# Ordering between the token-table scatters and the two list loads that read the table back

A Trainium2 kernel in Tile, reviewed for correctness before it was run.

## The reference

~~~python
import jax, jax.numpy as jnp
from jax import lax
import numpy as np
D_MODEL = 1024
BATCH = 1
SEQ = 1024
DEPTH = 1
D_MIX = D_MODEL
HG_WIDTH = D_MIX // 2
HG_HEADS = 4
HG_DK = HG_WIDTH // HG_HEADS
HG_DV = HG_WIDTH // HG_HEADS
HG_CHUNK = 64
POOL_WIDTH = D_MIX - HG_WIDTH
POOL_WINDOWS = (2, 4, 8, 16)
POOL_GROUPS = len(POOL_WINDOWS)
POOL_CG = POOL_WIDTH // POOL_GROUPS
IN_COLS = 4 * HG_WIDTH + POOL_WIDTH
N_EXPERTS = 64
TOP_K = 8
N_GROUP = 8
TOPK_GROUP = 4
D_EXPERT = 256
ROUTED_SCALE = 2.5
MOE_BLOCK = 128
LN_EPS = 1e-5
RMS_EPS = 1e-6
DEEPNORM_ALPHA = (2 * DEPTH) ** 0.25
DEEPNORM_BETA = (8 * DEPTH) ** -0.25
kernel_name = "hymba_hgrn2_pool_moe_deepnorm"
def layer_norm(x, g, b):
    xf = x.astype(jnp.float32)
    mu = xf.mean(-1, keepdims=True)
    var = jnp.square(xf - mu).mean(-1, keepdims=True)
    return ((xf - mu) * lax.rsqrt(var + LN_EPS) * g + b).astype(x.dtype)
def hgrn2_chunked(q, k, v, logf):
    B, S, H, DK = q.shape
    DV = v.shape[-1]
    NC = S // HG_CHUNK
    def to_chunks(t):
        return t.reshape(B, NC, HG_CHUNK, H, t.shape[-1]).transpose(1, 0, 3, 2, 4)
    qc, kc, vc, fc = (to_chunks(t) for t in (q, k, v, logf))
    causal = jnp.tril(jnp.ones((HG_CHUNK, HG_CHUNK), dtype=bool))[:, :, None]
    def step(state, inp):
        qb, kb, vb, fb = inp
        b = jnp.cumsum(fb, axis=2)
        o_inter = jnp.einsum('bhtk,bhkv->bhtv', qb * jnp.exp(b), state)
        diff = b[:, :, :, None, :] - b[:, :, None, :, :]
        decay = jnp.where(causal, jnp.exp(jnp.minimum(diff, 0.0)), 0.0)
        scores = jnp.einsum('bhtk,bhsk,bhtsk->bhts', qb, kb, decay)
        o_intra = jnp.einsum('bhts,bhsv->bhtv', scores, vb)
        b_last = b[:, :, -1:, :]
        k_dec = kb * jnp.exp(b_last - b)
        new_state = jnp.exp(b_last[:, :, 0, :])[..., None] * state + jnp.einsum('bhsk,bhsv->bhkv', k_dec, vb)
        return new_state, o_inter + o_intra
    s0 = jnp.zeros((B, H, DK, DV), jnp.float32)
    _, oc = lax.scan(step, s0, (qc, kc, vc, fc))
    return oc.transpose(1, 0, 3, 2, 4).reshape(B, S, H, DV)
def multiscale_pool(u, w_pool, pool_scale):
    B, S = u.shape[0], u.shape[1]
    uf = u.astype(jnp.float32)
    c = jnp.cumsum(uf, axis=1)
    pos = jnp.arange(1, S + 1, dtype=jnp.float32)
    outs = []
    for gi, w in enumerate(POOL_WINDOWS):
        cg = c[:, :, gi]
        prev = jnp.pad(cg, ((0, 0), (w, 0), (0, 0)))[:, :S]
        cnt = jnp.minimum(pos, float(w))[None, :, None]
        outs.append((cg - prev) / cnt - uf[:, :, gi])
    p = jnp.stack(outs, axis=2)
    p = jnp.einsum('bsgc,gcd->bsgd', p, w_pool.astype(jnp.float32))
    return (p.reshape(B, S, -1) * pool_scale).astype(u.dtype)
def hybrid_mixer(h, lb, w_in, hg_norm_g, w_pool, pool_scale, w_out):
    B, S, _ = h.shape
    proj = h @ w_in
    q, f_pre, i_v, g_out, u = jnp.split(proj, [HG_WIDTH, 2 * HG_WIDTH, 3 * HG_WIDTH, 4 * HG_WIDTH], axis=-1)
    f = lb + (1.0 - lb) * jax.nn.sigmoid(f_pre.astype(jnp.float32))
    k = 1.0 - f
    logf = jnp.log(f)
    qh = jax.nn.silu(q.astype(jnp.float32))
    shp = (B, S, HG_HEADS, HG_DK)
    o = hgrn2_chunked(qh.reshape(shp), k.reshape(shp), i_v.astype(jnp.float32).reshape(B, S, HG_HEADS, HG_DV), logf.reshape(shp))
    o = o * lax.rsqrt(jnp.mean(jnp.square(o), axis=-1, keepdims=True) + RMS_EPS)
    o = o.reshape(B, S, HG_WIDTH) * hg_norm_g * jax.nn.silu(g_out.astype(jnp.float32))
    p = multiscale_pool(u.reshape(B, S, POOL_GROUPS, POOL_CG), w_pool, pool_scale)
    mix = jnp.concatenate([o.astype(h.dtype), p], axis=-1)
    return mix @ w_out
def moe_ffn(h, w_router, router_bias, w_gate, w_up, w_down, ws_gate, ws_up, ws_down):
    B, S, D = h.shape
    T = B * S
    A = T * TOP_K
    NB = -(-(A + N_EXPERTS * (MOE_BLOCK - 1)) // MOE_BLOCK)
    xt = h.reshape(T, D)
    scores = jax.nn.sigmoid((xt @ w_router).astype(jnp.float32))
    sel = scores + router_bias.astype(jnp.float32)
    grp = sel.reshape(T, N_GROUP, N_EXPERTS // N_GROUP)
    grp_score = lax.top_k(grp, 2)[0].sum(-1)
    _, gidx = lax.top_k(grp_score, TOPK_GROUP)
    gmask = jax.nn.one_hot(gidx, N_GROUP, dtype=jnp.int32).sum(1) > 0
    emask = jnp.repeat(gmask, N_EXPERTS // N_GROUP, axis=1)
    _, eidx = lax.top_k(jnp.where(emask, sel, -jnp.inf), TOP_K)
    wts = jnp.take_along_axis(scores, eidx, axis=-1)
    wts = wts / wts.sum(-1, keepdims=True) * ROUTED_SCALE
    flat_e = eidx.reshape(A).astype(jnp.int32)
    flat_tok = jnp.repeat(jnp.arange(T, dtype=jnp.int32), TOP_K)
    flat_w = wts.reshape(A)
    order = jnp.argsort(flat_e, stable=True)
    se, stok, sw = flat_e[order], flat_tok[order], flat_w[order]
    counts = jnp.bincount(flat_e, length=N_EXPERTS)
    padded = ((counts + MOE_BLOCK - 1) // MOE_BLOCK) * MOE_BLOCK
    start = jnp.cumsum(counts) - counts
    pend = jnp.cumsum(padded)
    pstart = pend - padded
    dest = pstart[se] + (jnp.arange(A, dtype=jnp.int32) - start[se])
    tok_of_slot = jnp.full((NB * MOE_BLOCK,), T, dtype=jnp.int32).at[dest].set(stok)
    xpad = jnp.concatenate([xt, jnp.zeros((1, D), xt.dtype)], axis=0)
    xin = xpad[tok_of_slot].reshape(NB, MOE_BLOCK, D)
    blk_e = jnp.clip(jnp.searchsorted(pend, jnp.arange(NB) * MOE_BLOCK, side='right'), 0, N_EXPERTS - 1)
    def block_ffn(args):
        xb, e = args
        return (jax.nn.silu(xb @ w_gate[e]) * (xb @ w_up[e])) @ w_down[e]
    yb = lax.map(block_ffn, (xin, blk_e)).reshape(NB * MOE_BLOCK, D)
    y_assign = yb[dest] * sw[:, None].astype(yb.dtype)
    routed = jax.ops.segment_sum(y_assign, stok, num_segments=T)
    shared = (jax.nn.silu(xt @ ws_gate) * (xt @ ws_up)) @ ws_down
    return (routed + shared).reshape(B, S, D)
def setup_inputs(seed: int = 0) -> dict:
    key = jax.random.key(seed)
    ks = jax.random.split(key, 20)
    n = jax.random.normal
    f32 = jnp.float32
    col_scale = jnp.concatenate([
        jnp.ones((2 * HG_WIDTH,), f32), jnp.full((HG_WIDTH,), DEEPNORM_BETA, f32),
        jnp.ones((HG_WIDTH,), f32), jnp.full((POOL_WIDTH,), DEEPNORM_BETA, f32)])
    return {
        "x": n(ks[0], (BATCH, SEQ, D_MODEL), f32),
        "w_in": n(ks[1], (DEPTH, D_MODEL, IN_COLS), f32) * D_MODEL ** -0.5 * col_scale,
        "hg_lb_logits": n(ks[2], (DEPTH + 1, HG_WIDTH), f32) * 0.5,
        "hg_norm_g": 1.0 + 0.02 * n(ks[3], (DEPTH, HG_WIDTH), f32),
        "w_pool": n(ks[4], (DEPTH, POOL_GROUPS, POOL_CG, POOL_CG), f32) * POOL_CG ** -0.5 * DEEPNORM_BETA,
        "pool_scale": 1.0 + 0.02 * n(ks[5], (DEPTH, POOL_WIDTH), f32),
        "w_out": n(ks[6], (DEPTH, D_MIX, D_MODEL), f32) * D_MIX ** -0.5 * DEEPNORM_BETA,
        "ln1_g": 1.0 + 0.02 * n(ks[7], (DEPTH, D_MODEL), f32),
        "ln1_b": 0.02 * n(ks[8], (DEPTH, D_MODEL), f32),
        "w_router": n(ks[9], (DEPTH, D_MODEL, N_EXPERTS), f32) * D_MODEL ** -0.5,
        "router_bias": 0.01 * n(ks[10], (DEPTH, N_EXPERTS), f32),
        "w_gate": n(ks[11], (DEPTH, N_EXPERTS, D_MODEL, D_EXPERT), f32) * D_MODEL ** -0.5 * DEEPNORM_BETA,
        "w_up": n(ks[12], (DEPTH, N_EXPERTS, D_MODEL, D_EXPERT), f32) * D_MODEL ** -0.5 * DEEPNORM_BETA,
        "w_down": n(ks[13], (DEPTH, N_EXPERTS, D_EXPERT, D_MODEL), f32) * D_EXPERT ** -0.5 * DEEPNORM_BETA,
        "ws_gate": n(ks[14], (DEPTH, D_MODEL, D_EXPERT), f32) * D_MODEL ** -0.5 * DEEPNORM_BETA,
        "ws_up": n(ks[15], (DEPTH, D_MODEL, D_EXPERT), f32) * D_MODEL ** -0.5 * DEEPNORM_BETA,
        "ws_down": n(ks[16], (DEPTH, D_EXPERT, D_MODEL), f32) * D_EXPERT ** -0.5 * DEEPNORM_BETA,
        "ln2_g": 1.0 + 0.02 * n(ks[17], (DEPTH, D_MODEL), f32),
        "ln2_b": 0.02 * n(ks[18], (DEPTH, D_MODEL), f32),
    }
def reference(x, w_in, hg_lb_logits, hg_norm_g, w_pool, pool_scale, w_out, ln1_g, ln1_b,
              w_router, router_bias, w_gate, w_up, w_down, ws_gate, ws_up, ws_down, ln2_g, ln2_b):
    lower_bounds = jnp.cumsum(jax.nn.softmax(hg_lb_logits.astype(jnp.float32), axis=0), axis=0)
    h = x
    for layer in range(DEPTH):
        mix = hybrid_mixer(h, lower_bounds[layer], w_in[layer], hg_norm_g[layer], w_pool[layer],
                           pool_scale[layer], w_out[layer])
        h = layer_norm(DEEPNORM_ALPHA * h + mix, ln1_g[layer], ln1_b[layer])
        ffn = moe_ffn(h, w_router[layer], router_bias[layer], w_gate[layer], w_up[layer], w_down[layer],
                      ws_gate[layer], ws_up[layer], ws_down[layer])
        h = layer_norm(DEEPNORM_ALPHA * h + ffn, ln2_g[layer], ln2_b[layer])
    return h
_first_inputs = setup_inputs
def setup_inputs(seed=0):
    import zlib
    import numpy as np
    out = dict(_first_inputs(seed))
    spreads = {}
    factors = {'hg_lb_logits': 3.67,
     'hg_norm_g': 7.754,
     'pool_scale': 8.0,
     'ln2_g': 2.875,
     'ln2_b': 2.903}
    for name, (base, spread) in spreads.items():
        noise = np.random.default_rng([zlib.crc32(name.encode()), seed]).standard_normal(out[name].shape)
        drawn = base * np.exp(spread * noise) if base else spread * noise
        out[name] = __import__('jax').numpy.asarray(drawn.astype(out[name].dtype))
    for name, factor in factors.items():
        out[name] = (out[name] * factor).astype(out[name].dtype)
    return out
_narrow_inputs = setup_inputs
def setup_inputs(seed=0):
    out = dict(_narrow_inputs(seed))
    wider = {'hg_norm_g': 3.4, 'pool_scale': 5.06, 'ln2_g': 3.23, 'ln2_b': 3.23}
    for name, times in wider.items():
        mean = out[name].mean()
        out[name] = (mean + times * (out[name] - mean)).astype(out[name].dtype)
    return out
_drawn_inputs = setup_inputs
def setup_inputs(seed=0):
    import zlib
    import numpy as np
    out = dict(_drawn_inputs(seed))
    spreads = {}
    factors = {}
    for name, (base, spread) in spreads.items():
        noise = np.random.default_rng([zlib.crc32(name.encode()), seed]).standard_normal(out[name].shape)
        drawn = base * np.exp(spread * noise) if base else spread * noise
        out[name] = __import__('jax').numpy.asarray(drawn.astype(out[name].dtype))
    for name, factor in factors.items():
        out[name] = (out[name] * factor).astype(out[name].dtype)
    return out
~~~

## The kernel before

This version failed with a data race:

~~~text
RaceCondition: Single-core race (core 0)
READ(table_115) without proper synchronization with prior op WRITE(table_115) that updates DMASW0_49 to 112, but this READ only waited on DMASW0_49 >= 96. Both are SDMA packets (numbered per (queue, engine) ring, over the whole run, in the order their producers registered them): prior is packet #48 on SWDGE queue 0 (qPoolDynamic) engine 0; current is packets on SWDGE queue 0 (qPoolDynamic) engines 0,1,2,3,4,5,6,7,8,9,10,11,12,13,14,15 (#53 on engine 0): one is a single packet on engine 0 and the other is sprayed over several engines, of which that one is not known to move, alone, the bytes bot [cut]
Prior Instruction I-3290 :  PL DMACopy wait:S[PE_49]>=1398 out=[dt.float32@table_115_set:[[2, 73728], [1, 2]]] in=[dt.float32@pairs_124_set+36:[[128, 128], [1, 2]], dt.int32@slots_125_set+18:[[64, 128], [1, 1]], R[Pool_last_index_3288]] queue=qPoolDynamic mode=Copy oob_is_err=True cce_op=AluOpType.bypass single_packet=False ant_dge_precooked=False  update:S[DMASW0_49]+=16
Current Instruction I-4664 :  PL DMACopy wait:S[DMASW5_49]>=96 out=[dt.float32@made_4662_set:[[1024, 64], [1, 384]]] in=[dt.float32@table_115_set:[[2304, 64], [1, 384]]] queue=qPoolDynamic mode=Copy oob_is_err=True cce_op=AluOpType.bypass single_packet=False ant_dge_precooked=False  update:S[DMASW5_49]+=16
~~~

Parts that the change does not touch are left out, as marked.

~~~python
import itertools
import math
from contextlib import ExitStack
import concourse.bass as bass
import concourse.tile as tile
from concourse import mybir
from concourse._compat import with_exitstack
F32 = mybir.dt.float32
F32R = mybir.dt.float32r
BF16 = mybir.dt.bfloat16
I32 = mybir.dt.int32
U8 = mybir.dt.uint8
AF = mybir.ActivationFunctionType
ALU = mybir.AluOpType
P = 128
SEQ = 1024
D = 1024
NK = D // P
HEADS = 4
HALF = 512
NC4 = HALF // P
ALPHA = 2.0 ** 0.25
LN_EPS = 1e-5
RMS_EPS = 1e-6
EXPERTS = 64
FF = 256
SLOTS = 1152
DUMMY = 256
BIG = 3.0e38
CAPS = ((2, 192), (4, 176), (4, 160), (4, 152), (4, 148), (8, 144), (8, 136), (30, 128))
CAP = [cap for n, cap in CAPS for _ in range(n)]
SHARED_BY = (2, 2, 2, 4, 4, 4, 8, 8)
REST = [(c, m, P // n) for c, n in enumerate(SHARED_BY) for m in range(n)]
N_REST = len(REST)
WIDE = 152
MAX_BLOCKS = -(-(SEQ - CAP[-1]) // P)
LAST = 4
ROUTE_AT = 2
OUT0_AT = 5
ORDER = ("0 1 2 3 u3 u2 u1 u0", "0 1 u0 u1 2 3 u3 u2")
OUT_ORDER = [0, 1, 2, 4, 5, 6, 7, 3]
POP = (1, 2, 8)
XBANKS = (("lv", "pj", "mi", "pj"), ("lv", "pj"))
AT_END = (2, 3)
SLOTS_HI, SLOTS_LO, SLOTS_RAW = (5, 0), (4, 1), (3, 6)
AHEAD = 4
CALM = 6
BEHIND = 3
DROPS = 3
LISTED = 192
IN_RANGE = "ids, counts and blocks are worked out on the chip within these bounds for any scores"
@with_exitstack
def tile_layer(ctx: ExitStack, tc: tile.TileContext, x, w_in, hg_lb_logits, hg_norm_g, w_pool, pool_scale, w_out,
               ln1_g, ln1_b, w_router, router_bias, w_gate, w_up, w_down, ws_gate, ws_up, ws_down, ln2_g, ln2_b, out):
    nc = tc.nc
    PSUM = bass.MemoryType.PSUM
    SP = mybir.EngineType.SP
    x, w_in, w_out, w_pool, out = x[0], w_in[0], w_out[0], w_pool[0], out[0]
    w_router, w_gate, w_up, w_down = w_router[0], w_gate[0], w_up[0], w_down[0]
    const = ctx.enter_context(tc.tile_pool(name="const", bufs=1))
    psum = ctx.enter_context(tc.tile_pool(name="psum", bufs=1, space=PSUM))
    def bank(tag, shape=(P, 512)):
        return psum.tile([P, 512], F32, tag=tag, name=tag, bufs={"pj": 4, "lv": 2, "mi": 2}[tag])
# ... lines 64 to 72 left out
    def rsqrt(pool, src, n):
        y = pool.tile([P, n], F32, tag=f"rs_y{n}", name="rs_y", bufs=2)
        t = pool.tile([P, n], F32, tag=f"rs_t{n}", name="rs_t", bufs=2)
# ... lines 76 to 82 left out
    ident = const.tile([P, P], F32, name="ident")
    ones = const.tile([P, P], F32, name="ones")
    nc.vector.memset(ones, 1.0)
    mhalf = const.tile([P, 1], F32, name="mhalf")
    nc.vector.memset(mhalf, -0.5)
    par = const.tile([P, 32], F32, name="par")
    LB, OML, GN, PSC = 0, 4, 8, 12
    rc = ctx.enter_context(tc.tile_pool(name="rc", bufs=1))
    dram = ctx.enter_context(tc.tile_pool(name="dram", bufs=1, space=bass.MemoryType.DRAM))
    tk = ctx.enter_context(tc.tile_pool(name="tk", bufs=1))
    left = ctx.enter_context(ExitStack())
    rt = ctx.enter_context(tc.tile_pool(name="rt", bufs=1, side="right"))
    right = ctx.enter_context(ExitStack())
    b1 = right.enter_context(tc.tile_pool(name="b1", bufs=1, side="right"))
    a1 = left.enter_context(tc.tile_pool(name="a1", bufs=1))
    def t2(tag, bufs, dt=F32, shape=(P, HALF)):
        return a1.tile(list(shape), dt, tag=tag, name=tag, bufs=bufs)
    def rows_tile():
        return tk.tile([P, D], F32, tag="h", name="h", bufs=4)
    def x_parts(k, n):
        t = tk.tile([P, 2 * NK * WIDE], F32R, tag="xt", name="xt", bufs=2)
# ... lines 104 to 111 left out
    jp = b1.tile([P, HALF], I32, tag="mxh", name="jp", bufs=8)[:, :P]
# ... lines 113 to 119 left out
    masks = [a1.tile([P, P], U8, tag=f"mask{i}", name=f"mask{i}", bufs=1) for i in range(5)]
    inv_cnt = a1.tile([P, 16], F32, name="inv_cnt")
# ... lines 122 to 136 left out
    def setup_params():
        ps = bank("mi")
        nc.tensor.transpose(ps[:, :16], stage[0:16, :P], ident[0:16, 0:16])
        raw = const.tile([P, 16], F32, name="rawpar")
        nc.vector.tensor_copy(raw, ps[:, :16])
        mx = const.tile([P, 4], F32, name="mxpar")
        ex = const.tile([P, 8], F32, name="expar")
# ... lines 144 to 153 left out
    wph = a1.tile([P, 4, P], F32R, name="wph")
    wpl = a1.tile([P, 4, P], F32R, name="wpl")
    def load_piece(src, shape, eng=None):
        raw = b1.tile([P, 512], F32, tag="wraw", name="wraw", bufs=3)
        hi = b1.tile([P, 512], F32R, tag="whi", name="whi", bufs=4)
        lo = b1.tile([P, 512], F32R, tag="wlo", name="wlo", bufs=4)
# ... lines 160 to 170 left out
    GROUPS = [[((0, 1, 2, 3), (0,)), ((0, 1, 2, 3), (1,))], [((0, 1), (0, 1)), ((2, 3), (0, 1))]]
    BATCHES = [[(0, 1), (2, 3)], [(0, 1), (2, 3)]]
# ... lines 173 to 191 left out
    carry_u = [a1.tile([P, 16], F32, tag=f"cu{g}", name=f"cu{g}") for g in range(4)]
    S = {}
    def x_transposed(hf, xts):
        xh = [a1.tile([P, 4, HALF], F32R, tag="xh", name="xh", bufs=2) for _ in range(2)]
        xl = [a1.tile([P, 4, HALF], F32R, tag="xl", name="xl", bufs=2) for _ in range(2)]
# ... lines 197 to 229 left out
    def make_silu(tag, bufs, ps):
        sg = t2("sg", 1)
        nc.scalar.activation(sg, ps, AF.Sigmoid)
        q = t2(tag, bufs) if tag != "q" else a1.tile([P, NC4, P + P // 2], F32, tag="qq", name="qq", bufs=2)
# ... lines 234 to 247 left out
    def scores_begin(r):
# ... lines 249 to 253 left out
        for c in range(NC4):
            nc.tensor.matmul(r["ps"][c // 2][:, c % 2, :], chunks(k)[:, c, :], q[:, c, :], start=True, stop=True)
        r["sc"] = t2("sc", 1)
        for c in range(2):
            nc.vector.tensor_tensor(chunks(r["sc"])[:, 2 * c:2 * c + 2, :], r["ps"][c][:, :, :P], ident[:, None, :].to_broadcast([P, 2, P]), op=ALU.mult)
        r["e"] = r["f"]
        r["eb"] = t2("eb", 2)
        r["used"] = 0
    def scores_level(i, r):
# ... lines 263 to 266 left out
        if lv > 1:
            ps = bank("lv")[:, :HALF // 2].rearrange("p (c n l) -> p c n l", c=NC4, l=lv)
        sc, qc = (r[x].rearrange("p (c n s l) -> p s c n l", c=NC4, s=2, l=lv)[:, 1] for x in ("sc", "qp"))
        m = 64 if lv == 64 else P
        for c in range(NC4 if lv > 1 else 0):
            nc.tensor.matmul(ps[:m, c], chunks(r["k"])[:, c, :m], qc[:, c], start=True, stop=True)
        if lv >= 32:
            for j in range(P // (2 * lv)):
                s = slice(2 * lv * j, 2 * lv * j + lv)
                nc.scalar.activation(sc[s, :, j], ps[s, :, j], AF.Copy)
        else:
            m = masks[i].rearrange("p (n s l) -> p s n l", s=2, l=lv)[:, 1]
            if lv > 1:
                nc.vector.copy_predicated(sc, m[:, None].to_broadcast([P, NC4, P // (2 * lv), lv]), ps)
            else:
                for c in range(2):
                    nc.vector.copy_predicated(sc[:, 2 * c:2 * c + 2], m[:, None].to_broadcast([P, 2, P // 2, 1]), r["ps"][c][:, :, P:].rearrange("p c (n l) -> p c n l", l=1))
        nc.vector.tensor_mul(k[:, :, 0, :], k[:, :, 0, :], e[:, :, 1:2].to_broadcast([P, n, lv]))
        nc.vector.tensor_mul(q[:, :, 1, :], q[:, :, 1, :], e[:, :, 0:1].to_broadcast([P, n, lv]))
# ... lines 286 to 288 left out
    def state(hf, h, r):
# ... lines 290 to 298 left out
        s_new = a1.tile([P, NC4, P], F32, tag="S", name="S", bufs=2)
# ... lines 300 to 308 left out
        if hf == 0:
            S[h] = a1.tile([P, P], F32, name=f"S{h}")
            nc.gpsimd.tensor_copy(S[h], prev)
        return r["qp"], states
    def mixed(slot, src_fn):
        m = t2("mix", 1)
        src_fn(m)
        hi = b1.tile([P, HALF], F32R, tag="mxh", name="mxh", bufs=8)
        lo = b1.tile([P, HALF], F32R, tag="mxl", name="mxl", bufs=8)
        split(hi, lo, m)
        return hi, lo
    def head_out(h, v, sc, qe, states, gs):
        ps = bank("mi")
        for c in range(NC4):
            st = states[c]
            nc.tensor.matmul(chunks(ps)[:, c, :], chunks(sc)[:, c, :], chunks(v)[:, c, :], start=True, stop=st is None)
            if st is not None:
                nc.tensor.matmul(chunks(ps)[:, c, :], chunks(qe)[:, c, :], st, start=False, stop=True)
# ... lines 327 to 365 left out
    lng, lnb = [rt.tile([P, D], F32, tag="yc", name=name, bufs=2) for name in ("lng", "lnb")]
    def row_bcast(dst, src, eng=nc.gpsimd):
        eng.dma_start(dst, bass.AP(tensor=src.tensor, offset=src.offset, ap=[[0, P], [1, src.shape[-1]]]))
    def layer_norm(pool, ts, g, b, hf):
        n = len(ts)
        mv = pool.tile([P, n, 2], F32, tag=f"mv{n}", name="mv", bufs=2)
        var = pool.tile([P, n], F32, tag=f"var{n}", name="var", bufs=2)
        for i, t in enumerate(ts):
            st = pool.tile([P, 2, 6], F32, tag="st", name="st", bufs=2)
# ... lines 375 to 378 left out
        if hf:
            rstd = pool.tile([P, n], F32, tag="rstd", name="rstd", bufs=2)
# ... lines 381 to 390 left out
    def out_project(hf, mx, groups):
        hts = {}
        after = []
        for tiles, cols in groups:
# ... lines 395 to 400 left out
            for i, k in enumerate(OUT_ORDER):
# ... lines 402 to 407 left out
                if after and i == ROUTE_AT:
                    with tc.issue_after(last_mm[0].ins):
                        after.pop()()
            for (t, n), ps in pss.items():
# ... lines 412 to 430 left out
    def route_early(t0, pair):
        got = []
        def scores():
            got.append(choose(t0, pair))
            with tc.issue_after(scored[0].ins):
                preset(t0, pair)
        def places():
# ... lines 438 to 446 left out
    def drop(n):
        for i in range(min(n, len(drops))):
            with tc.issue_after(last_mm[0].ins):
                sc = drops.pop(0)()
            if i == 0:
                tc.add_manual_dep(sc.ins, last_mm[0].ins.name, mybir.DependencyInfo(mybir.DependencyClass.Sync, mybir.DependencyReason.DATA), reason="a few at a time")
    h_ext = dram.tile([SEQ + DUMMY, D], F32, name="h_ext")
    acc = dram.tile([SEQ + DUMMY, D], F32, name="acc")
    table = dram.tile([EXPERTS * SLOTS, 2], F32, name="table")
    def setup_dram(z):
        for i in range(DUMMY // P):
            nc.gpsimd.dma_start(h_ext[SEQ + i * P:SEQ + (i + 1) * P, :], z)
            nc.gpsimd.dma_start(acc[SEQ + i * P:SEQ + (i + 1) * P, :], z)
        nc.gpsimd.dma_start(table.rearrange("(e s) o -> e (s o)", s=SLOTS)[:, :2 * LISTED], z[:EXPERTS, :2 * LISTED])
    wr = rt.tile([P, NK * P], F32R, tag="xc", name="wr", bufs=2).rearrange("p (k e) -> p k e", k=NK)
    passing = rt.tile([P, NK * P], F32, tag="xc", name="passing", bufs=2)
    places = dict(zip(("lt", "s", "sel", "m8", "gt", "eq", "wscr"), (0, 256, 384, 512, 640, 768, 896, 1024)))
    bias_b = rt.tile([P, EXPERTS], F32, name="bias_b")
    lower = rt.tile([P, 8, 8], F32, name="lower")
    stacked = rt.tile([P, EXPERTS], F32, name="stacked")
    ebase = rt.tile([P, EXPERTS], F32, name="ebase")
    tri = rt.tile([P, P], BF16, name="tri")
    onesb = rc.tile([P, P], BF16, name="onesb")
    pairs = rt.tile([P, SEQ // P, 8, 2], F32, name="pairs")
    slots = rt.tile([P, SEQ // P, 8], I32, name="slots")
    eighth = rc.tile([P, 8], F32, name="eighth")
    sum_c = rc.tile([P, 2], F32, name="sum_c")
    tmp_c = rc.tile([P, 2, 8], F32, name="tmp_c")
    m_sum = rc.tile([P, EXPERTS], BF16, name="m_sum")
    iota_e = rc.tile([P, EXPERTS], F32, name="iota_e")
    wr_raw = b1.tile([P, HALF], F32, tag="mxl", name="wr_raw", bufs=8).rearrange("p (k e) -> p k e", k=NK)
    def setup_router():
# ... lines 479 to 482 left out
        nc.vector.tensor_add(stacked, ident[:, :EXPERTS], ident[:, EXPERTS:])
        nc.gpsimd.iota(ebase, pattern=[[SLOTS, EXPERTS]], base=1, channel_multiplier=0, allow_small_or_imprecise_dtypes=True)
        nc.gpsimd.iota(iota_e, pattern=[[1, EXPERTS]], base=0, channel_multiplier=0, allow_small_or_imprecise_dtypes=True)
        nc.gpsimd.iota(pairs[:, :, :, 0], pattern=[[P, SEQ // P], [0, 8]], base=0, channel_multiplier=1, allow_small_or_imprecise_dtypes=True)
# ... lines 487 to 494 left out
        nc.vector.memset(m_sum, 0.0)
    scatters = []
    def rtile(tag, shape, dt=F32):
        if tag in ("gsc", "gr"):
# ... lines 499 to 503 left out
        return rt.tile([P, 2] + shape, dt, tag=tag, name=tag, bufs=1)
    def choose(t0, hts):
        T = len(hts)
# ... lines 507 to 509 left out
        else:
            both = [wp.tile([P, 2048], F32R, tag=t, name=t, bufs=n[0]).rearrange("p (c a b) -> p c a b", c=2, b=2 * P)
# ... lines 512 to 549 left out
        gr = rtile("gr", [8])
        nc.vector.tensor_reduce(gr, gt, axis=mybir.AxisListType.X, op=ALU.add)
        nc.vector.tensor_scalar(gr, gr, 3.5, -1.0e30, op0=ALU.is_gt, op1=ALU.mult)
        selm = rtile("eq", [8, 8])
# ... lines 554 to 565 left out
    def slots_of(t0, chosen):
        hts, mb, mk, s = chosen
        T = len(hts)
# ... lines 569 to 576 left out
        ws = rtile("ws", [])
        nc.vector.tensor_reduce(ws, wt, axis=mybir.AxisListType.X, op=ALU.add)
        nc.vector.reciprocal(ws, ws)
        for t in range(T):
# ... lines 581 to 610 left out
    def to_table(t, j):
        sc = nc.gpsimd.indirect_dma_start(out=table[:, :], out_offset=bass.IndirectOffsetOnAxis(ap=slots[:, t, j:j + 1], axis=0),
                                          in_=pairs[:, t, j, :], in_offset=None)
        for o in scatters:
            tc.declare_no_dep(sc.ins, o.ins, reason="each token of an expert has a slot of its own")
        scatters.append(sc)
        return sc
    def list_up(t0, placed, ps, sels, first, last):
        code, c8, wt, pos = placed
        for t in range(2):
            for j in range(8):
                sel = sels[j % len(sels)]
                at = cp.tile([P, LISTED], F32, tag="at", name="at", bufs=2)
# ... lines 624 to 632 left out
    cnt = rc.tile([P, 1], F32, name="cnt")
    col = rc.tile([P, 2], F32, name="col")
    ids_i = rc.tile([1, EXPERTS], I32, name="ids_i")
    nblk = rc.tile([1, EXPERTS], F32, name="nblk")
    nblk_i = rc.tile([1, EXPERTS + 1], I32, name="nblk_i")
    caps_i = rc.tile([1, EXPERTS], I32, name="caps_i")
    idx_a = rc.tile([P, EXPERTS], I32, name="idx_a")
    idx_c = rc.tile([P, len(SHARED_BY)], I32, name="idx_c")
    idx_s = rc.tile([64, N_REST], I32, name="idx_s")
    gate_a = rc.tile([P, EXPERTS], F32, name="gate_a")
    gate_s = rc.tile([64, N_REST], F32, name="gate_s")
    def rank_experts(mb):
        E = EXPERTS
# ... lines 646 to 654 left out
        key = rc.tile([P, E], F32, name="key")
        nc.vector.scalar_tensor_tensor(key, pc[:, 0:E], float(E), iota_e, op0=ALU.mult, op1=ALU.subtract)
        rank = rc.tile([P, 1], F32, name="rank")
        nc.vector.tensor_scalar(key, key, col[:, 1:2], None, op0=ALU.is_gt, op1=ALU.add, accum_out=rank)
        perm = rc.tile([P, E], F32, name="perm")
# ... lines 660 to 664 left out
        loads = rc.tile([1, E], F32, name="loads")
        nc.vector.tensor_copy(loads, p2[0:1, E:2 * E])
        return perm, loads
    def count_blocks(loads):
        E = EXPERTS
        over = rc.tile([1, E], F32, name="over")
# ... lines 671 to 680 left out
        worst = rc.tile([1, 1], F32, name="worst")
        nc.vector.tensor_reduce(worst, nblk, axis=mybir.AxisListType.X, op=ALU.max)
        nc.vector.tensor_copy(nblk_i[:, E:], worst)
    def rank_tables(perm):
        E = EXPERTS
        p3 = bank("mi")
        nc.tensor.matmul(p3[:, 0:E], lists[:E, 0:P], perm[:E], start=True, stop=True)
        nc.vector.tensor_copy(idx_a, p3[:, 0:E])
        for i, n in enumerate((64, 32, 16)):
            same = made[:E, i * P:(i + 1) * P]
            nc.vector.tensor_copy(same.rearrange("p (m s) -> p m s", s=n), lists[:E, None, P:P + n].to_broadcast([E, P // n, n]))
            nc.tensor.matmul(p3[:, (1 + i) * E:(2 + i) * E], same, perm[:E], start=True, stop=True)
        for q in range(2):
            n = P if q == 0 else 64
            nc.tensor.matmul(p3[:n, (4 + q) * E:(5 + q) * E], lists[E:, q * P:q * P + n], perm[E:], start=True, stop=True)
        for i, n in enumerate((64, 32, 16)):
            cs = [c for c, by in enumerate(SHARED_BY) if by == P // n]
# ... lines 698 to 701 left out
                for m in range(P // n):
                    nc.vector.tensor_copy(ix[n * m:n * m + n], pv[n * m:n * m + n, :, m])
            else:
                own = tmp_c[:, :len(cs)]
                nc.vector.tensor_mul(own, pv, eighth[:, None, :].to_broadcast([P, len(cs), P // n]))
                nc.vector.tensor_reduce(sum_c[:, :len(cs)], own, axis=mybir.AxisListType.X, op=ALU.add)
                nc.vector.tensor_copy(ix, sum_c[:, :len(cs)])
        nc.vector.tensor_copy(idx_s, p3[0:64, E:E + N_REST])
        nc.vector.tensor_copy(gate_a, p3[:, 4 * E:5 * E])
        nc.vector.tensor_copy(gate_s, p3[0:64, 5 * E:5 * E + N_REST])
    turns = {}
    def slot(tag, n, shape, dt, early=False):
        if not early:
            turns[tag] = turns.get(tag, -1) + 1
        pool, bufs = (wp, n[0]) if early or turns[tag] % sum(n) >= n[1] else (cp, n[1])
        return pool.tile([P, shape], dt, tag=tag, name=tag, bufs=bufs)
    sent = []
    def load_piece_of(w, j, early=False, into=None, wide=False):
        raw = into or [slot("raw", SLOTS_RAW, 1024, F32, early) for _ in range(2)]
        for q in range(2):
            if j < 2:
                src = w[q].rearrange("(p k) f -> p (k f)", k=NK)[:, j * 1024:(j + 1) * 1024]
            else:
                src = w[2].rearrange("(j p) f -> j p f" if wide else "(p j) f -> j p f", j=2)[q]
            sent.append(nc.sync.dma_start(raw[q], src).ins)
            if not early and len(sent) <= 6 + 2 * CALM and len(sent) > 6 + BEHIND:
                tc.add_manual_dep(sent[-1], sent[-1 - BEHIND].name, mybir.DependencyInfo(mybir.DependencyClass.Sync, mybir.DependencyReason.DATA), reason="the lists of tokens come between")
        return raw
    def split_halves(raw, eng=None, early=False):
        parts = [slot(tag, n, 2048, F32R, early) for tag, n in (("hi", SLOTS_HI), ("lo", SLOTS_LO))]
        for q in range(2):
            split(*[t[:, q * 1024:(q + 1) * 1024] for t in parts], raw[q], eng)
            yield parts
    def split_columns(raw, j):
        parts = [slot(tag, n, 2048, F32R) for tag, n in (("hi", SLOTS_HI), ("lo", SLOTS_LO))]
        for q in range(2):
            for kh in range(2):
                split(*[t.rearrange("p (q h k f) -> p q h k f", q=2, h=2, f=P)[:, q, kh] for t in parts],
                      raw[kh][q].rearrange("p (k f) -> p k f", k=4)[:, :, j * P:(j + 1) * P])
            yield parts
    def is_wide(r):
        return r is not None and P < CAP[r] <= WIDE
    w_shared = (ws_gate[0], ws_up[0], ws_down[0])
    xT = x_transposed(0, x_first)
    with tc.issue_after(last_split[0].ins):
        for i in range(3):
            prefetch()
    setup_masks()
    def setup_later(after):
        z = rows_tile()
        first = nc.gpsimd.memset(z, 0.0)
        tc.add_manual_dep(first.ins, after.name, mybir.DependencyInfo(mybir.DependencyClass.Sync, mybir.DependencyReason.DATA), reason="the loads that the start needs come first")
        with tc.issue_after(first.ins):
            setup_rest(z)
    def setup_rest(z):
        setup_dram(z)
        row_bcast(lng, ln1_g[0])
        row_bcast(lnb, ln1_b[0])
        nc.gpsimd.dma_start(wr_raw, w_router.rearrange("(p k) e -> p k e", k=NK))
        row_bcast(bias_b, router_bias[0])
    wpr = t2("gs", 2)
    nc.gpsimd.dma_start(wpr.rearrange("p (g c) -> p g c", g=4), w_pool.rearrange("g c d -> c g d"))
    split(wph.rearrange("p g c -> p (g c)"), wpl.rearrange("p g c -> p (g c)"), wpr)
    mx = [[None] * 8 for _ in range(2)]
    pend = []
    def head_parts(hf, h, r):
        def lv(*idx):
            for j in idx:
                scores_level(j, r)
        def p0():
            scores_begin(r)
            lv(0)
        def p3():
            r["qe"], r["st"] = state(hf, h, r)
        def p4():
            mx[hf][h] = head_out(h, r["v"], r["sc"], r["qe"], r["st"], r["g"])
        return [p0, lambda: lv(1), lambda: lv(2), lambda: lv(3), lambda: lv(4), lambda: lv(5), lambda: lv(6), p3, p4]
    for hf in range(2):
        if hf:
            xT = x_transposed(1, [])
        r = {}
        for i, (kind, h) in enumerate(kinds[hf]):
            if hf == 1 and i == OUT0_AT:
                out_project(0, mx[0], GROUPS[0])
                pend = [step for steps in itertools.zip_longest(routing, pend) for step in steps if step]
            if hf == 0 and i == 2:
                setup_later(last_mm[0].ins)
            if hf == 0 and i == 12:
                with tc.issue_after(last_split[0].ins):
                    setup_router()
            ps = project(kind, h, xT, lambda: pend and pend.pop(0)())
            drop(DROPS)
            if hf == 0 and i == 0:
                with tc.issue_after(last_mm[0].ins):
                    setup_params()
            if kind == "f":
                r = {}
                r["k"], r["f"] = make_f(h, ps)
            elif kind == "q":
                r["q"] = make_silu("q", 2, ps)
            elif kind == "v":
                r["v"] = make_v(ps)
            elif kind == "g":
                r["g"] = make_silu("gs", 2, ps)
            else:
                mx[hf][4 + h] = pool_mix(hf, h, ps)
            for _ in range(POP[1] if len(pend) > POP[2] else POP[0]):
                if pend:
                    pend.pop(0)()
            if kind == "g":
                pend += head_parts(hf, h, r)
    while pend:
        pend.pop(0)()
    drop(len(drops))
    left.close()
    wp = left.enter_context(tc.tile_pool(name="wp", bufs=1))
    shared = []
    def shared_weights():
        raws = [load_piece_of(w_shared, j, True) for j in range(3)]
        shared.extend(list(split_halves(raws[j], None, True))[-1] for j in range(3))
    out_project(1, mx[1], GROUPS[1])
    right.close()
    cp = right.enter_context(tc.tile_pool(name="cp", bufs=1, side="right"))
    made = rt.tile([P, D], F32, tag="yc", name="made", bufs=2)
    kept = made[:, :2 * LISTED].rearrange("p (s o) -> p s o", o=2)
    lists, seats = [made[:, c:c + LISTED] for c in (2 * LISTED, 3 * LISTED)]
    sels = [made[:, 4 * LISTED:4 * LISTED + P], passing[:, places["wscr"]:places["wscr"] + P]]
    sels = [t.rearrange("p (a e) -> p a e", a=2) for t in sels]
    nc.gpsimd.iota(seats, pattern=[[1, LISTED]], base=SEQ, channel_multiplier=0, allow_small_or_imprecise_dtypes=True)
    for q in range(2):
        nc.gpsimd.dma_start(kept[q * EXPERTS:(q + 1) * EXPERTS], table.rearrange("(e s) o -> e s o", s=SLOTS)[:, 0:LISTED, :])
    listed = bank("pj")[:, :LISTED]
    list_up(late[0][0], late[0][2], listed, sels, True, False)
    perm, counts = rank_experts(late[1][1][1])
    placed = slots_of(late[1][0], late[1][1])
    empty = rc.tile([P, 1], F32, name="empty")
    nc.vector.tensor_scalar(empty, cnt, float(SEQ), None, op0=ALU.add)
    nc.vector.scalar_tensor_tensor(lists[:EXPERTS], seats[:EXPERTS], empty[:EXPERTS], seats[:EXPERTS], op0=ALU.is_ge, op1=ALU.mult)
    nc.vector.tensor_add(kept[:EXPERTS, :, 0], kept[:EXPERTS, :, 0], lists[:EXPERTS])
    list_up(late[1][0], placed, listed, sels, False, True)
    for q in range(2):
        e = slice(q * EXPERTS, (q + 1) * EXPERTS)
        nc.vector.tensor_add(lists[e], listed[e], kept[e, :, q])
    rank_tables(perm)
    with tc.issue_after(placed_at[0].ins):
        count_blocks(counts)
    def gather(g, idx):
        nc.gpsimd.indirect_dma_start(out=g, out_offset=None, in_=h_ext[:, :], in_offset=bass.IndirectOffsetOnAxis(ap=idx, axis=0))
        return g
    def extra_rows():
        return cp.tile([P, D], F32, tag="xg", name="xg", bufs=3)
    def transposed(g, n, put):
        gv = g.rearrange("p (m k) -> p k m", k=NK)
        for kh in range(2):
            ps = bank("lv").rearrange("p (k t) -> p k t", k=4)[:, :, :n]
            for k in range(4):
                nc.tensor.transpose(ps[:, k, :], gv[:n, kh * 4 + k, :], ident[:n, :n])
            put(kh, ps)
    def tokens_a(g, n):
        xh, xl = split_tiles(NK, n)
        transposed(g, n, lambda kh, ps: split(xh[:, kh * 4:kh * 4 + 4], xl[:, kh * 4:kh * 4 + 4], ps))
        return xh, xl
    def tokens_c(g, n):
        xc = [rt.tile([P, NK * P], F32R, tag="xc", name="xc", bufs=2) for _ in range(2)]
        views = [x.rearrange("p (m k s t) -> p s k m t", k=NK, s=2, t=n) for x in xc]
        def put(kh, ps):
            for i, v in enumerate(views):
                split(*[v[:, s, kh * 4:kh * 4 + 4] for s in range(2)], ps[:, :, 64 * i:64 * i + 64].rearrange("p k (m t) -> p k m t", t=n))
        transposed(g, P, put)
        return [v[:, i] for v in [x.rearrange("p (m k s t) -> p m k s t", k=NK, s=2, t=n) for x in xc] for i in range(64 // n)]
    def gu_w(pieces, k):
        return [t.rearrange("p (g k f) -> p g k f", g=2, k=4)[:, :, k % 4, :] for t in pieces[k // 4]]
    def d_w(pieces, j, n):
        return [t[:, j * D + n * 512:j * D + (n + 1) * 512] for t in pieces[2]]
    def swiglu(pg, pu, gate, n):
        sg = wp.tile([P, FF], F32, tag="sg", name="sg", bufs=2)
        nc.scalar.activation(sg[:n], pg, AF.Silu)
        h = wp.tile([P, FF], F32, tag="hh", name="hh", bufs=2)
        if gate is None:
            nc.vector.tensor_mul(h[:n], sg[:n], pu)
        else:
            nc.vector.scalar_tensor_tensor(h[:n], sg[:n], gate[:n], pu, op0=ALU.mult, op1=ALU.mult)
        return h
    def h_transposed(h, n):
        ps = bank("mi")
        hv = h.rearrange("p (m j) -> p j m", j=2)
        for j in range(2):
            nc.tensor.transpose(ps[:, j * n:(j + 1) * n], hv[:n, j, :], ident[:n, :n])
        return ps[:, :2 * n]
    def h_tile(tag):
        return wp.tile([P, 2 * P + 64], F32R, tag=tag, name=tag, bufs=2)
    def h_tiles():
        return [h_tile(t) for t in ("hTh", "hTl")]
    class UnitA:
        n = P
        def x(self, k):
            return [t[:, k, :] for t in self.xT]
        def y_tile(self):
            return cp.tile([P, D], F32, tag="ya", name="ya", bufs=2)
        def gate_up(self, part):
            if part == 0:
                self.pg = bank("pj")
            for k in range(NK // 2 * part, NK // 2 * (part + 1)):
                wh, wl = gu_w(self.w, k)
                mm3(self.pg[:self.n], *self.x(k), wh, wl, k == 0, k == NK - 1)
            if part:
                self.h = swiglu(self.pg[:self.n, :FF], self.pg[:self.n, FF:], self.gate, self.n)
        def turn(self):
            n = self.n
            ph = h_transposed(self.h, n)
            hT = [t[:, :2 * n] for t in h_tiles()]
            split(*hT, ph)
            self.hT = [t.rearrange("p (j t) -> p j t", j=2) for t in hT]
        def down(self):
            y = self.y_tile()
            for n in range(2):
                ps = bank("pj")
                for j in range(2):
                    wh, wl = d_w(self.w, j, n)
                    mm3(ps[:self.n], self.hT[0][:, j, :], self.hT[1][:, j, :], wh, wl, j == 0, j == 1)
                self.take_y(y[:self.n, n * 512:(n + 1) * 512], ps[:self.n], n)
            self.store(y)
    class Shared(UnitA):
        gate = None
        def __init__(self, t, w):
            self.t, self.w = t, w
        def load(self):
            self.g = extra_rows()
            nc.sync.dma_start(self.g, h_ext[self.t * P:(self.t + 1) * P, :])
        def tokens(self):
            self.xT = tokens_a(self.g, self.n)
        def y_tile(self):
            return self.g
        def take_y(self, y, ps, n):
            nc.vector.scalar_tensor_tensor(y, self.g[:, n * 512:(n + 1) * 512], ALPHA, ps, op0=ALU.mult, op1=ALU.add)
        def store(self, y):
            nc.sync.dma_start(acc[self.t * P:(self.t + 1) * P, :], y)
    class SharedHeld(Shared):
        def load(self):
            self.g, self.held = h_parts[self.t]
        def tokens(self):
            pass
        def x(self, k):
            return self.held[k]
        def gate_up(self, part):
            with tc.issue_after(scored[0].ins):
                super().gate_up(part)
    class SharedLast(Shared):
        def y_tile(self):
            return sums[self.t]
        def take_y(self, y, ps, n):
            nc.vector.tensor_add(y, y, ps)
        def store(self, y):
            pass
    class Routed(UnitA):
        def __init__(self, r):
            self.r = r
            self.n = min(CAP[r], P)
        def load(self):
            self.g = rows_tile()
            gather(self.g[:self.n], idx_a[:self.n, self.r:self.r + 1])
# ... lines 963 to 969 left out
    class Rest:
# ... lines 971 to 982 left out
        def gate_up(self, part):
# ... lines 984 to 994 left out
            f = rt.tile([64, D], F32, tag="yc", name="fold", bufs=2)[:, :2 * FF]
# ... lines 996 to 1003 left out
        def down(self):
            n, cut = self.n, CAP[self.r] - P
            y = rt.tile([64, D], F32, tag="yc", name="yc", bufs=2)
# ... lines 1007 to 1015 left out
            s = scatter_add(y[:cut], idx_s[:cut, self.r:self.r + 1])
            tc.declare_no_dep(s.ins, self.routed.sent.ins, reason="one expert's tokens are distinct")
    class Wide:
        def __init__(self, r, lead):
# ... lines 1020 to 1034 left out
        def gate_up(self, part):
# ... lines 1036 to 1046 left out
            g, u = [wp.tile([P, FF], F32, tag=t, name=t, bufs=2)[:, :n] for t in ("sg", "hh")]
# ... lines 1048 to 1058 left out
        def down(self):
            r, n, cut = self.r, self.n, self.n - P
            y = cp.tile([P, D], F32, tag="ya", name="ya", bufs=2)
            rest = rt.tile([64, D], F32, tag="yc", name="yc", bufs=2)
# ... lines 1063 to 1078 left out
            s = scatter_add(rest[:cut], idx_s[:cut, r:r + 1])
            tc.declare_no_dep(s.ins, sent.ins, reason="one expert's tokens are distinct")
    def scatter_add(y, idx):
        return nc.gpsimd.indirect_dma_start(out=acc[:, :], out_offset=bass.IndirectOffsetOnAxis(ap=idx, axis=0),
# ... lines 1083 to 1093 left out
    spare = [lambda: [cp.tile([P, D], F32, tag="ya", name="ya", bufs=2) for _ in range(2)]]
# ... lines 1095 to 1174 left out
    for u in range(n_shared):
        step(u, units[u])
    with tc.manual_schedule(engines={mybir.EngineType.PE}):
        for u in range(n_shared, len(units)):
            step(u, units[u])
# ... lines 1180 to 1195 left out
    def overflow_block(e_sp, start):
        pair = rt.tile([P, 2], F32, name="o_pair")
        ix = rt.tile([P, 1], I32, name="o_ix")
        tv = table.rearrange("(e s) o -> e s o", s=SLOTS)
        nc.sync.dma_start(pair, tv[bass.ds(e_sp, 1), bass.ds(start, P), :].rearrange("o p c -> p (o c)"))
        nc.vector.tensor_copy(ix, pair[:, 0:1])
# ... lines 1202 to 1208 left out
        xc = [rt.tile([P, NK * P], F32, tag="xc", name="xc", bufs=2) for _ in range(2)]
# ... lines 1210 to 1224 left out
        y = cp.tile([P, D], F32, tag="ya", name="ya", bufs=2)
# ... lines 1226 to 1233 left out
    def fill_table():
        pad = slot("raw", SLOTS_RAW, 1024, F32, True)[:EXPERTS, :2 * DUMMY].rearrange("p (s o) -> p s o", o=2)
        nc.gpsimd.memset(pad, 0)
        nc.gpsimd.iota(pad[:, :, 0], pattern=[[1, DUMMY]], base=SEQ, channel_multiplier=0, allow_small_or_imprecise_dtypes=True)
        tv = table.rearrange("(e s) o -> e s o", s=SLOTS)
        for c in range(0, SLOTS, DUMMY):
            n = min(DUMMY, SLOTS - c)
            nc.gpsimd.dma_start(tv[:, c:c + n, :], pad[:, :n, :])
        scatters.clear()
        for t in range(SEQ // P):
            for j in range(8):
                to_table(t, j)
    worst = load_i(nblk_i[0:1, EXPERTS:EXPERTS + 1], 0, MAX_BLOCKS, mybir.ALL_ENGINES)
    with tc.If(worst > 0):
        fill_table()
        with tc.For_i(0, EXPERTS) as r:
            blocks_r = load_i(nblk_i[0:1, bass.ds(r, 1)], 0, MAX_BLOCKS, mybir.ALL_ENGINES)
            e_sp = load_i(ids_i[0:1, bass.ds(r, 1)], 0, EXPERTS - 1, [SP])
            cap_sp = load_i(caps_i[0:1, bass.ds(r, 1)], CAP[-1], CAP[0], [SP])
            with tc.For_i(0, blocks_r) as b:
                start = nc.s_assert_within(cap_sp + b * P, CAP[-1], SLOTS - P, skip_runtime_bounds_check_because=IN_RANGE)
                overflow_block(e_sp, start)
    squared = [None]
# ... lines 1257 to 1260 left out
    def finish(t):
        y = sums[t]
        sm = rt.tile([P, 4], F32, tag="sm", name="sm", bufs=8)
        scr = cp.tile([P, D], F32, tag="ya", name="ya", bufs=2)
# ... lines 1265 to 1274 left out
    finish(0)
    with tc.issue_after(squared[0].ins):
        last[1].gate_up(1)
    finish(1)
    with tc.issue_after(squared[0].ins):
        last[0].turn()
    finish(4)
    finish(5)
    with tc.issue_after(squared[0].ins):
        last[0].down()
    with tc.issue_after(squared[0].ins):
        last[1].turn()
    finish(2)
    with tc.issue_after(squared[0].ins):
        last[1].down()
    finish(6)
    finish(7)
    finish(3)
_INS = ["x", "w_in", "hg_lb_logits", "hg_norm_g", "w_pool", "pool_scale", "w_out", "ln1_g", "ln1_b", "w_router", "router_bias",
        "w_gate", "w_up", "w_down", "ws_gate", "ws_up", "ws_down", "ln2_g", "ln2_b"]
def kernel(**inputs):
# ... lines 1296 to 1300 left out
    for name in _INS:
        a = np.ascontiguousarray(inputs[name])
        arrays[f"in_{name}_dram"] = a
        args.append(nc.dram_tensor(f"in_{name}_dram", a.shape, mybir.dt.from_np(a.dtype), kind="ExternalInput").ap())
    args.append(nc.dram_tensor("out_0_dram", (1, SEQ, D), F32, kind="ExternalOutput").ap())
# ... lines 1306 to 1310 left out
~~~

## The change

The routed pairs of the first four token tiles are scattered into the DRAM `table` by 32 indirect DMAs that are declared independent of each other. The lists of all experts are then loaded back into `kept` by two DMAs. The change records an explicit synchronising dependency from each of those two loads to every scatter issued so far, so that the lists are read only once all pairs have landed.

~~~diff
--- before.py
+++ after.py
@@ -828,9 +828,11 @@
     sels = [made[:, 4 * LISTED:4 * LISTED + P], passing[:, places["wscr"]:places["wscr"] + P]]
     sels = [t.rearrange("p (a e) -> p a e", a=2) for t in sels]
     nc.gpsimd.iota(seats, pattern=[[1, LISTED]], base=SEQ, channel_multiplier=0, allow_small_or_imprecise_dtypes=True)
     for q in range(2):
-        nc.gpsimd.dma_start(kept[q * EXPERTS:(q + 1) * EXPERTS], table.rearrange("(e s) o -> e s o", s=SLOTS)[:, 0:LISTED, :])
+        read = nc.gpsimd.dma_start(kept[q * EXPERTS:(q + 1) * EXPERTS], table.rearrange("(e s) o -> e s o", s=SLOTS)[:, 0:LISTED, :])
+        for sc in scatters:
+            tc.add_manual_dep(read.ins, sc.ins.name, mybir.DependencyInfo(mybir.DependencyClass.Sync, mybir.DependencyReason.DATA), reason="the lists are read whole")
     listed = bank("pj")[:, :LISTED]
     list_up(late[0][0], late[0][2], listed, sels, True, False)
     perm, counts = rank_experts(late[1][1][1])
     placed = slots_of(late[1][0], late[1][1])
~~~

## The check

The check is the build for the chip, then a run in the instruction-level simulator with its race detector on. The run must end, and the outputs must be finite and agree with the reference within bounds. The ways it can end:

A. it passes
B. a data race: two accesses to the same memory (SBUF, PSUM or DRAM) that nothing orders, a PSUM bank conflict among them
C. a semaphore race: a wait that different increments can meet, or an increment or clear that is not ordered with a wait and can change what the wait sees
D. deadlock or hang: instructions wait on each other for ever, whether the build finds the cycle, the simulator stops, or the run times out
E. NaN or inf turns up in an output or on the way
F. wrong values: finite, but they differ from the reference by more than the check allows
G. a read of memory that was never written or still holds another tile's data, or an access out of bounds
H. the build refuses the kernel: no space, an operand or instruction that the hardware rules do not allow, or a check of the builder such as low-precision accumulation
I. the chip stops the program with an error

## The review, before the run

**What the report shows.** The prior write reads `pairs+36` and `slots+18`. `pairs` has 16 elements per tile and 2 per choice, so this is t=2, j=2, which is scatter 18 if they are traced tile by tile. It is packet #48 on lane DMASW0 and raises that lane to 112. The load is packet #53 on lane 5.

In `drop`, only the first scatter of each three gets `tc.add_manual_dep(sc.ins, last_mm[0].ins.name, ...)`. Under that numbering 18 is such a first one, and so are 21, 24, 27 and 30. That makes exactly four DMAs between #48 and #53. The held-back scatters therefore run after scatters traced later than them. The automatic dependency of the load evidently did not reach scatter 18.

**Does the change close it.** `add_manual_dep(a, b.name)` makes a wait for b at every other use, for example `first.ins` after `after.name`, and `sent[-1]` after `sent[-1 - BEHIND].name`. Here the load waits for the scatter, so the direction is right. The class is `Sync`, so a semaphore wait is due, not just queue order. The Trainium skill's page "DMA: Bandwidth & Descriptors" says sharing a queue does not make an earlier write visible to a later read, and only the full completion count does.

**Is the list complete.** `to_table` appends each scatter to `scatters`. `drop(len(drops))` empties the queue before `left.close()`, well before the loads. Tiles 4 to 7 go through `list_up` in SBUF and PSUM. `scatters.clear()` is only in `fill_table`, traced later. So 4 × 8 = 32 scatters are covered for each of q=0 and q=1, and both loads are inside the loop.

**Semaphore counts.** There are eight lanes at 16 per DMA. The load's wait on its own lane, `DMASW5_49>=96`, proves only #45 and earlier. The new edges should add waits for the newest scatter on each remaining lane, including DMASW0 ≥ 112. Several waits on one DMA should be ordinary for the framework.

**Cycle or slot deadlock.** Every new edge points to an instruction traced earlier. The scatters need `pairs`, `slots` and a projection matmul, and none of these needs `made`. `made` takes a "yc" slot released by `lng` or `lnb`, as before. No new tile is allocated. Safe.

**Scatter against scatter.** `declare_no_dep` rests on distinct slots per expert, and the earlier run raised no race on these pairs before it reached the load. The zeroing of `table` in `setup_dram` is many SWDGE DMAs earlier.

**Initialised reads.** The load covers 192 slots × 2 = 384 elements per expert. `setup_dram` zeroes `[:, :2 * LISTED]`, the same 384. Empty seats become SEQ+i with i < 192, inside the 256 dummy rows. Safe.

**The `made` tile.** `kept` is columns 0 to 383, `lists` 384 to 575, `seats` 576 to 767 and the first selector 768 to 895. These are disjoint. `rank_tables` reuses 0 to 383 only after `lists` has been formed from `kept`, and tile dependencies order that.

**PSUM.** `rank_tables` uses six 64-column ranges of one bank, each a complete start/stop product. `listed` holds its own "pj" tile across both calls. The change touches neither.

**Overflow path.** `fill_table` repeats undeclared-order scatters, then `overflow_block` reads `table`. It gets no manual edges. It runs only if `worst > 0`, and it sits behind runtime control flow.

**Numerics.** The change alters ordering only, not arithmetic.

**Least trusted place.** The first doubt is whether all manual edges survive into emitted waits, given that the automatic one was lost. The second is the similar `declare_no_dep` on the `acc` scatter-adds: the next expert's add must still wait for both the main and the rest scatter of the previous expert. The earlier run stopped before reaching that code. Those are single pairs rather than 32 reordered writes, and no line shown holds one back behind its partner.

Chances: A 0.62, B 0.21, C 0.01, D 0.03, E 0.01, F 0.05, G 0.03, H 0.03, I 0.01.

Forecast: A

## The result

The version failed with a data race.

~~~text
PsumBankConflict: PSUM bank conflict (core 0): PE WRITE(mi_4882) and the earlier PE WRITE(mi_4882) both use PSUM bank 7, partitions 0-31, and nothing orders them: the earlier instruction is PE instruction #2147 and engine PE is only synchronized with PE instructions through #2141. PSUM collision: two Tensor Engine matmuls from different row tiles (stationary operands at SBUF partitions 0 and 64, tiling mode 64x128) write the same PSUM bank quadrant (partitions 0-127 and 0-127) without ordering. The PE array runs different row tiles of one tiling mode concurrently; on trn2 this is NRT error 1004 (PSUM_COLLISION) at 4 or more fp32 columns per matmul and silently wrong sums at 1-2 columns. Order the two with a semaphore wait, or put them on different banks. (neuron-cc's scheduler fences such pairs, in a pass concourse does not run; Tile serializes the accesses to each PSUM bank.)
Prior Instruction I-4890 :  PE Matmult wait:S[DVE_49]>=1063 out=[dt.float32@mi_4882_set+192:[[512, 128], [1, 64]]] in=[dt.float32@perm_4763_set:[[64, 64], [1, 64]], dt.float32@made_4662_set+256:[[1024, 64], [1, 128]]] start_tensor_calc=True stop_tensor_calc=True tile_size=(64, 128) tile_position=(0, 0) 
Current Instruction I-4891 :  PE Matmult out=[dt.float32@mi_4882_set+256:[[512, 128], [1, 64]]] in=[dt.float32@perm_4763_set+4096:[[64, 64], [1, 64]], dt.float32@made_4662_set+65920:[[1024, 64], [1, 128]]] start_tensor_calc=True stop_tensor_calc=True tile_size=(64, 128) tile_position=(64, 0) 
~~~

## The repair

A later version passed the same check. Against the failing version:

~~~diff
--- before.py
+++ after.py
@@ -684,37 +684,38 @@
     def rank_tables(perm):
         E = EXPERTS
         p3 = bank("mi")
         nc.tensor.matmul(p3[:, 0:E], lists[:E, 0:P], perm[:E], start=True, stop=True)
         nc.vector.tensor_copy(idx_a, p3[:, 0:E])
         for i, n in enumerate((64, 32, 16)):
             same = made[:E, i * P:(i + 1) * P]
             nc.vector.tensor_copy(same.rearrange("p (m s) -> p m s", s=n), lists[:E, None, P:P + n].to_broadcast([E, P // n, n]))
             nc.tensor.matmul(p3[:, (1 + i) * E:(2 + i) * E], same, perm[:E], start=True, stop=True)
+        p4 = bank("mi")
         for q in range(2):
             n = P if q == 0 else 64
-            nc.tensor.matmul(p3[:n, (4 + q) * E:(5 + q) * E], lists[E:, q * P:q * P + n], perm[E:], start=True, stop=True)
+            nc.tensor.matmul(p4[:n, q * E:(q + 1) * E], lists[E:, q * P:q * P + n], perm[E:], start=True, stop=True)
         for i, n in enumerate((64, 32, 16)):
             cs = [c for c, by in enumerate(SHARED_BY) if by == P // n]
             r0 = (1 + i) * E + REST.index((cs[0], 0, n))
             pv = p3[:, r0:r0 + len(cs) * P // n].rearrange("p (c m) -> p c m", c=len(cs))
             ix = idx_c[:, cs[0]:cs[-1] + 1]
             if n >= 32:
                 for m in range(P // n):
                     nc.vector.tensor_copy(ix[n * m:n * m + n], pv[n * m:n * m + n, :, m])
             else:
                 own = tmp_c[:, :len(cs)]
                 nc.vector.tensor_mul(own, pv, eighth[:, None, :].to_broadcast([P, len(cs), P // n]))
                 nc.vector.tensor_reduce(sum_c[:, :len(cs)], own, axis=mybir.AxisListType.X, op=ALU.add)
                 nc.vector.tensor_copy(ix, sum_c[:, :len(cs)])
         nc.vector.tensor_copy(idx_s, p3[0:64, E:E + N_REST])
-        nc.vector.tensor_copy(gate_a, p3[:, 4 * E:5 * E])
-        nc.vector.tensor_copy(gate_s, p3[0:64, 5 * E:5 * E + N_REST])
+        nc.vector.tensor_copy(gate_a, p4[:, 0:E])
+        nc.vector.tensor_copy(gate_s, p4[0:64, E:E + N_REST])
     turns = {}
     def slot(tag, n, shape, dt, early=False):
         if not early:
             turns[tag] = turns.get(tag, -1) + 1
         pool, bufs = (wp, n[0]) if early or turns[tag] % sum(n) >= n[1] else (cp, n[1])
         return pool.tile([P, shape], dt, tag=tag, name=tag, bufs=bufs)
     sent = []
     def load_piece_of(w, j, early=False, into=None, wide=False):
         raw = into or [slot("raw", SLOTS_RAW, 1024, F32, early) for _ in range(2)]
~~~

## Which parts matter

Each of these was run through the same check:

- only the part of the repair at lines 693 to 695 (from `for q in range(2):`) of the failing version: read memory that it had not written, or went out of bounds ("RuntimeError: Attempt to read data for psum tensor mi_4882 (id: 217) accessed memory that's potentially conflicting with /   - mi_3946 (line 63, id: 189)")

## Why

The race is in `rank_tables`, which the change does not touch. The function takes one PSUM bank, `p3 = bank("mi")`, and writes six 64-column ranges of it with matmuls whose operands start at two different partitions.

The first four products contract over partitions 0 to 63. They are `p3[:, 0:E]` from `lists[:E, 0:P]` and `perm[:E]`, then the three from `same = made[:E, i * P:(i + 1) * P]` and `perm[:E]`. The last two contract over partitions 64 to 127: `nc.tensor.matmul(p3[:n, (4 + q) * E:(5 + q) * E], lists[E:, q * P:q * P + n], perm[E:], start=True, stop=True)`. Operands that start at partition 0 select row tile 0, and operands that start at 64 select row tile 64.

The printed offsets identify the pair.
- **I-4890** writes at +192 and reads `made` at +256. With E = 64, `(1 + i) * E` is 192 for i = 2, and `i * P` is 256. Its tile position is (0, 0).
- **I-4891** writes at +256, which is `(4 + q) * E` for q = 0. It reads `perm` at 4096 = 64 × 64 and `made` at 65920 = 64 × 1024 + 384, which is partition 64 and the first column of `lists`. Its tile position is (64, 0).

Both write all 128 partitions of bank 7. I-4890 is printed with a wait on DVE, which fits its need for the copy into `same`. I-4891 is printed with no wait. PE is synchronised with its own instructions only through #2141, and the earlier write is #2147. Nothing therefore holds row tile 64 back until row tile 0 has finished. The column ranges are disjoint, but the rule goes by bank and quadrant.

The earlier version contained the same matmuls and was stopped first at the read of `table`. In this run the two loads of `kept` must already have been executed, because `lists` is formed from `kept` and feeds these matmuls. The race on `table` was not reported again. The added edges thus did their work, and they touch neither matmul named in this message.

The repair takes `p4 = bank("mi")` and sends both products from partitions 64 to 127 there. `p3` is still read afterwards, so `p4` gets the other of the two "mi" slots and hence another bank. Within `rank_tables`, each of the two banks is now written from one row tile only. This removes the shared bank, so it is a cure rather than a silenced check.

The reader lines, `nc.vector.tensor_copy(gate_a, p4[:, 0:E])` and the one for `gate_s`, do not remove the race but must go with it. The run of lines 693 to 695 alone shows this. It moved the products but left `gate_a` and `gate_s` reading columns of `p3` from 256 on, which nothing then writes. The simulator refused a read of `mi_4882` whose bytes conflicted with `mi_3946`. The full repair passed.

Two things are not settled. The message says "Tile serializes the accesses to each PSUM bank", yet no wait was emitted between these two PE instructions. Program order on one engine was probably taken as enough, but no output shows it. A semaphore wait between the two groups on one bank, which the message also offers, was not run.

## On a chip

Yes, it can do harm: PSUM — Partial Sum Buffer in the Trainium skill reports that two TensorE writes from different row tiles of one tiling mode into one bank and quadrant raise error 1004 at four or more fp32 columns, and these matmuls write 64 columns each. Whether this particular pair would overlap in time on a chip is not shown.

## The review in hindsight

The review gave A 0.62 and B 0.21. The step that went wrong is this: "`rank_tables` uses six 64-column ranges of one bank, each a complete start/stop product." The paragraph ended with "The change touches neither." It checked that the output columns were disjoint and that no accumulation group stayed open, and took that as enough for one bank.

The contraction side was not checked. The printed lines show `lists[:E, 0:P]` with `perm[:E]`, then `lists[E:, q * P:q * P + n]` with `perm[E:]`, all into `p3`. Those slices start at partitions 0 and 64, so they are two row tiles writing one bank. This was visible before any run.

The review did observe that "The earlier run stopped before reaching that code", but applied it only to the scatter-adds on `acc`. The same holds for `rank_tables`, which consumes the lists whose load had raced. Being untouched by the change was no evidence that it had ever passed.

Its analysis of the `table` edges held up: direction, completeness and the need for a semaphore were right, and that race did not come back. The place it trusted least, whether the manual edges survive, was not where the run failed.

## What to carry to other kernels

When several matmuls write one PSUM bank, compare the start partitions of their stationary and moving operands, not only their output columns. Matmuls of one tiling mode with K = 64 at partitions 0 and 64 are different row tiles that can run at once, so where they would write the same bank and quadrant, give each its own bank or order them with a semaphore wait or an explicit drain. When outputs move to another bank, move every reader with them. After a repair to an early race, review the code behind it as if it had never been checked.
